# A change to a kernel

A Trainium2 kernel in Tile. Each change is traced through the code before it is run; then its result is given, and at the end why.

## The inputs

From the reference program:

~~~python
D_MODEL = 1024
BATCH = 1
SEQ = 512
DEPTH = 1
MEM_LEN = 256
POOL_WINDOWS = (2, 4, 8, 16)
POOL_GROUPS = 4
POOL_GROUP_DIM = D_MODEL // 8
POOL_DIM = POOL_GROUPS * POOL_GROUP_DIM
MLA_HEADS = 8
QK_NOPE_DIM = 128
QK_ROPE_DIM = 64
V_HEAD_DIM = 128
Q_LORA_RANK = 384
KV_LORA_RANK = 256
MLA_V_DIM = MLA_HEADS * V_HEAD_DIM
ROPE_THETA = 10000.0
Q_BLOCK = 128
XATTN_HEADS = 4
XATTN_HEAD_DIM = 128
XATTN_DIM = XATTN_HEADS * XATTN_HEAD_DIM
N_BRANCHES = 3
IN_SPLIT_SIZES = (POOL_DIM, Q_LORA_RANK, KV_LORA_RANK, QK_ROPE_DIM, XATTN_DIM, N_BRANCHES * D_MODEL)
D_IN = sum(IN_SPLIT_SIZES)
N_GROUPS = 4
EXPERTS_PER_GROUP = 8
N_EXPERTS = N_GROUPS * EXPERTS_PER_GROUP
TOP_K = 2
D_EXPERT = D_MODEL // 4
MOE_BLOCK = 128
RMS_EPS = 1e-6
NEG_INF = -1e30
kernel_name = "hybrid_pool_mla_memxattn_hmoe"
~~~

## The kernel

This version passes the check below. Parts that the changes do not touch are left out, as marked.

~~~python
from contextlib import ExitStack
import numpy as np
import concourse.bass as bass
import concourse.tile as tile
from concourse import mybir
from concourse._compat import with_exitstack
F32 = mybir.dt.float32
F32R = mybir.dt.float32r
BF16 = mybir.dt.bfloat16
I32 = mybir.dt.int32
AF = mybir.ActivationFunctionType
OP = mybir.AluOpType
AX = mybir.AxisListType.X
PSUM = bass.MemoryType.PSUM
DRAM = bass.MemoryType.DRAM
T = 512
D = 1024
MEM = 256
KD = 8
HEADS = 8
XHEADS = 4
WINDOWS = (2, 4, 8, 16)
NG = 4
EPG = 8
NE = 32
DE = 256
CAP = 64
EPS = 1e-6
# ... lines 29 to 36 stand in the diff
    nc = tc.nc
    v, s, g, pe = nc.vector, nc.scalar, nc.gpsimd, nc.tensor
    def pool(name, **kw):
        return tc.tile_pool(name=name, bufs=1, reuse_waits="tile", **kw)
    opened = []
    class Scope:
        def __init__(self, name, **kw):
            self.cm = pool(name, **kw)
            self.p = self.cm.__enter__()
            opened.append(self)
        def close(self):
            self.cm.__exit__(None, None, None)
            opened.remove(self)
    cst = Scope("cst").p
    U = Scope("u").p
    G2s = Scope("g2")
    G2 = G2s.p
    G1s = Scope("g1", side="right")
    G1 = G1s.p
    dram = Scope("dram", space=DRAM).p
    PAs = Scope("pa", space=PSUM)
    PA = PAs.p
    n = [0]
    def nm(b):
        n[0] += 1
        return f"{b}{n[0]}"
    def ut(dt=F32, shape=(128, 512)):
        return U.tile(list(shape), dt, tag="u", name=nm("u"), bufs=25)
    def gt(dt=F32, shape=(128, 512)):
        return G1.tile(list(shape), dt, tag="g", name=nm("g"), bufs=36)
    def mt(dt=F32, shape=(128, 512)):
        return G2.tile(list(shape), dt, tag="m", name=nm("m"), bufs=6)
    def rt(dt=F32, shape=(128, 1024)):
        return U.tile(list(shape), dt, tag="r", name=nm("r"), bufs=3)
# ... lines 71 to 167 stand in the diff
    c1 = 6.28125
    c2 = 2029.0 / 2 ** 20
# ... lines 170 to 177 stand in the diff
        v.scalar_tensor_tensor(t, m, -c1, ang, op0=OP.mult, op1=OP.add)
        v.scalar_tensor_tensor(t, m, -c2, t, op0=OP.mult, op1=OP.add)
        v.scalar_tensor_tensor(t, m, -c3, t, op0=OP.mult, op1=OP.add)
        if quarter:
            g.tensor_scalar(t, t, float(np.pi / 2), 0.0, op0=OP.add, op1=OP.add)
# ... lines 183 to 214 stand in the diff
        v.tensor_tensor(cur[:, :e], cur[:, :e], K[:, C_CNT + 16 * gi:C_CNT + 16 * gi + e], op=OP.mult)
# ... lines 216 to 483 stand in the diff
    L = R1[:, :, 0:36]
    for t in range(4):
        v.scalar_tensor_tensor(L[:, t], lgs[t][:, 0:36], r2[:, t:t + 1], brb, op0=OP.mult, op1=OP.add)
    sm = cst.tile([128, 16, 4], F32, name="sm")
    def bc(x, *shape):
        while len(x.shape) < len(shape):
            x = x.unsqueeze(len(x.shape))
# ... lines 491 to 494 left out
        v.tensor_reduce(mx, x, axis=AX, op=OP.max)
        v.tensor_tensor(tmp, x, bc(mx, 128, 4, w), op=OP.is_equal)
        v.scalar_tensor_tensor(tmp, tmp, -100.0, row(c, w), op0=OP.mult, op1=OP.add)
        v.tensor_reduce(ix, tmp, axis=AX, op=OP.min)
        v.tensor_tensor(dst, tmp, bc(ix, 128, 4, w), op=OP.is_equal)
# ... lines 500 to 510 left out
    A2 = R2[:, :, 96:128]
    t32 = R1[:, :, 64:96]
    first_max(A1, Le, t32, sm[:, 2], sm[:, 3], C_IO32, 32)
    v.scalar_tensor_tensor(Le, A1, NEG, Le, op0=OP.mult, op1=OP.add)
    first_max(A2, Le, t32, sm[:, 4], sm[:, 5], C_IO32, 32)
    Ab = ut(BF16, (128, 4, 32))
    v.tensor_tensor(Ab, A1, A2, op=OP.add)
# ... lines 518 to 525 stand in the diff
    v.tensor_tensor(t4, Lg, bc(sm[:, 0], 128, 4, 4), op=OP.subtract)
    s.activation(t4, t4, AF.Exp)
    v.tensor_reduce(sm[:, 6], t4, axis=AX, op=OP.add)
    v.tensor_tensor(sm[:, 7], sm[:, 4], sm[:, 2], op=OP.subtract)
    s.activation(sm[:, 8], sm[:, 7], AF.Exp)
    v.scalar_tensor_tensor(sm[:, 9], sm[:, 8], 1.0, sm[:, 6], op0=OP.add, op1=OP.mult)
    v.reciprocal(sm[:, 10], sm[:, 9])
# ... lines 533 to 542 left out
    v.scalar_tensor_tensor(Rw, A2, float(T), Rw, op0=OP.mult, op1=OP.add)
# ... lines 544 to 546 left out
        return x.rearrange("p t (a b) -> p t a b", b=2)
    v.tensor_copy(I6[:, :, :, :, 0], pairs(Rw))
    v.tensor_copy(I6[:, :, :, :, 1], pairs(Wd))
    v.tensor_tensor(I6[:, :, :, :, 2], pairs(Wd), I6[:, :, :, :, 1].bitcast(F32), op=OP.subtract)
    v.tensor_copy(INF[:, :, :, 6], bc(tok, 128, 4, 16))
    v.tensor_copy(INF[:, :, :, 7], bc(r2, 128, 4, 16))
    v.tensor_tensor(INF[:, :, :, 8], bc(r2, 128, 4, 16), INF[:, :, :, 7].bitcast(F32), op=OP.subtract)
# ... lines 554 to 563 stand in the diff
    toks = K[:, C_TOKS:C_TOKS + 128].unsqueeze(1).broadcast_to([128, 4, 128])
    def pair(cd, inf, wts, scatter):
        P = ut(F32R, (128, 4, 2, CAP))
        v.tensor_tensor(P, iota, cd.unsqueeze(3).broadcast_to([128, 4, 2, CAP]), op=OP.is_equal)
        P2 = P.rearrange("p t a b -> p t (a b)")
        ips = bank(PC, "inf", 1, (128, 10))
        for t in range(4):
# ... lines 571 to 594 left out
        gu = bank(PC, "gu", 1)
# ... lines 596 to 602 left out
        tp = bank(PC, "at", 1, (128, 2, 128))
# ... lines 604 to 622 left out
        yh, yl = rt(F32R), rt(F32R)
        for hf in range(2):
            hs = slice(hf * 512, (hf + 1) * 512)
# ... lines 626 to 629 left out
        PT = ut(F32R, (128, 4, 128))
        v.tensor_tensor(PT, toks, tk.unsqueeze(2).broadcast_to([128, 4, 128]), op=OP.is_equal)
        for t in range(4):
            for hf in range(2):
                hs = slice(hf * 512, (hf + 1) * 512)
                cb = bank(PC, "cb", 1)
                pe.matmul(cb, lhsT=PT[:, t], rhs=yh[:, hs], start=True, stop=False)
                pe.matmul(cb, lhsT=PT[:, t], rhs=yl[:, hs], start=False, stop=True)
                dst = ACC[:, t].rearrange("p a b -> p (a b)")[:, hs]
                v.tensor_tensor(dst, dst, cb, op=OP.add)
    NP = NE // 2
    for p in range(NP):
# ... lines 642 to 648 stand in the diff
                    yt = rt()
                    nc.sync.dma_start(yt, Y[b * T + t * 128:b * T + (t + 1) * 128])
                    dst = ACC[:, t].rearrange("p a b -> p (a b)")
                    g.tensor_tensor(dst, dst, yt, op=OP.add)
    with tc.If(nc.values_load(flag[0:1, 0:1], min_val=0, max_val=1) > 0):
        cdd = dram.tile([NP, 128, 4, 2], F32, name="cdd")
        ind = dram.tile([NP, 128, 4, 10], F32, name="ind")
# ... lines 656 to 658 left out
        with tc.For_i(0, NP, 1) as p:
# ... lines 660 to 666 left out
            for b in range(2):
                gu = W1.tile([128, KD, 2 * DE], F32, tag="gua", name=nm("gu"), bufs=3)
                wd = W1.tile([128, 2, D], F32, tag="wda", name=nm("wd"), bufs=3)
                src = a["w_e"].rearrange("(q two) p f -> q two p f", two=2)[bass.ds(p, 1), b].rearrange("a p f -> p (a f)")
# ... lines 671 to 682 left out
        s.activation(junk, x, AF.Square, accum_out=fs[:, 2 * t:2 * t + 1])
# ... lines 684 to 686 left out
    while opened:
        opened[-1].close()
def score_blocks(t, i):
    b = t[:, 128 * i:128 * i + 128]
    return bass.AP(tensor=b.tensor, offset=b.offset, ap=[list(b.ap[0]), [384, i + 1], [1, 128]])
def layout(i):
    f = lambda x: np.ascontiguousarray(x)
    c = np.zeros((128, C_END), np.float32)
# ... lines 695 to 702 stand in the diff
    c[:, C_IO4:C_IO4 + 4] = np.arange(4)
    c[:, C_IO32:C_IO32 + 32] = np.arange(32)
    c[:, C_TOKID:C_TOKID + 4] = ar[:, None] + 128 * np.arange(4)
    half = np.arange(0, 64, 2, dtype=np.float32) / np.float32(64)
    invf = np.float32(1.0) / (np.float32(10000.0) ** half).astype(np.float32)
    c[:, C_INVF] = np.tile(invf, 4)
    c[:, C_SGN] = np.tile(np.repeat(np.array([-1.0, 1.0]), 32), 2)
    for gi, w in enumerate(WINDOWS):
        c[:, C_CNT + 16 * gi:C_CNT + 16 * (gi + 1)] = np.float32(w) / np.minimum(np.arange(16) + 1, w).astype(np.float32)
    def cols(x, m):
        return x.reshape(m, 128).T
    p = np.concatenate([cols(i["mix_norm_g"], 8), cols(i["mem_norm_g"], 8), cols(i["q_norm_g"], 3), cols(i["kv_norm_g"], 2),
                        cols(i["pool_scale"], 4), cols(i["gate_b"], 24), cols(i["ffn_norm_g"], 8)], axis=1)
    def ktile(w):
        return w.reshape(-1, 128, w.shape[1]).transpose(1, 0, 2)
    def mtiles(w, m):
        k = w.shape[0] // 128
        return f(w.reshape(k, 128, m, 128).transpose(2, 1, 0, 3).reshape(m, 128, k * 128))
    w = i["w_in"][0]
# ... lines 722 to 728 stand in the diff
    gu = gu.transpose(0, 2, 1, 3).reshape(NE, 128, 4096)
# ... lines 730 to 735 stand in the diff
        "positions": f(i["positions"].reshape(1, T)),
        "w_in": mtiles(order, 38),
# ... lines 738 to 746 stand in the diff
        "w_r": f(np.concatenate([ktile(i["w_router_group"][0]), ktile(i["w_router_expert"][0])], axis=2)),
        "b_r": f(np.concatenate([i["b_router_group"][0], i["b_router_expert"][0]]).reshape(1, 36)),
        "w_e": f(np.concatenate([gu, wd], axis=2)),
        "final_g": f(i["final_norm_g"].reshape(1, D)),
    }
def kernel(**inputs):
    import concourse.bacc as bacc
# ... lines 754 to 762 left out
~~~

## The check

Each version is built for the chip and then run in the instruction-level simulator with its race detector on. The run must end, and the outputs must be finite and agree with the reference within bounds. A version can fail by a data race, a semaphore race, a deadlock, NaN or inf, wrong values, a read of memory that it has not written, or a refusal by the build. The simulator fills memory that was never written with NaN and refuses most reads of bytes that still belong to an earlier tile. Tile gives a tile its slot at its first write; tiles of one tag take their slots in the order in which the code first writes them, while other ready work may be reordered; a deadlock over slots is found when the kernel is built. The race detector takes semaphore waits and drains, with what follows from them, as order. Queue order serves between TensorE's matmuls and transposes, except in the row-tile case below; on another engine it does not order a compute instruction's write after an earlier compute instruction's read, whatever the distance. It also counts as data races, when nothing orders them, two engines on one PSUM bank and 32-partition quadrant, reads included; two matmuls from different row tiles of one tiling mode into one bank and quadrant; and two Pool instructions in which different Q7 cores both read or both write the same 16 partitions, the cores being counted from each operand's start partition. A wait on an engine's compute instruction covers its earlier compute instructions. Most reads of SBUF or PSUM bytes last written under another tensor's name are refused, padding included.

## Change 1, to the kernel above

~~~diff
--- before.py
+++ after.py
@@ -29,8 +29,9 @@
 BIG = 1024.0
 NEG = -1e30
 PE_PAIRS = 4
-C_IDENT, C_ONES, C_MASK, C_TRI, C_IOTA1, C_TOKS = 0, 128, 256, 384, 512, 640
-C_IO4, C_IO32, C_TOKID, C_TILE, C_INVF, C_SGN, C_CNT, C_END = 768, 772, 804, 808, 812, 813, 814, 878
+C_IDENT, C_ONES, C_IOTA1, C_TOKS, C_IO4, C_IO32 = 0, 128, 256, 384, 512, 516
+C_TOKID, C_TILE, C_INVF, C_SGN, C_CNT, C_END = 548, 552, 556, 557, 558, 622
+B_IDENT, B_ONES, B_MASK, B_TRI = 0, 128, 256, 384
 P_MIX, P_MEM, P_Q, P_KV, P_PS, P_GB, P_FFN, P_END = 0, 8, 16, 19, 21, 25, 49, 57
 @with_exitstack
 def trunk_and_moe(ctx, tc, a, out):
@@ -71,97 +72,179 @@
     def bank(p, tag, bufs, shape=(128, 512)):
         return p.tile(list(shape), F32, tag=tag, name=nm(tag), bufs=bufs)
     def mmb():
-        return bank(PA, "mm", 3)
+        return bank(PA, "mm", 4)
     K = cst.tile([128, C_END], F32, name="K")
-    nc.sync.dma_start(K, a["consts"])
     PR = cst.tile([128, P_END], F32, name="PR")
-    nc.sync.dma_start(PR, a["params"])
     KB = cst.tile([128, 512], BF16, name="KB")
     ident = K[:, C_IDENT:C_IDENT + 128]
     ones = K[:, C_ONES:C_ONES + 128]
     eps = cst.tile([128, 1], F32, name="eps")
-    g.memset(eps, EPS)
     wr = cst.tile([128, KD, 36], F32, name="wr")
     brb = cst.tile([128, 36], F32, name="brb")
+    sync = nc.sync
     def sub_lo(lo, x, hi, eng):
         eng.tensor_tensor(lo, x, hi.bitcast(F32), op=OP.subtract)
-    def split(hi, lo, x, eng=None):
-        s.copy(hi, x)
-        sub_lo(lo, x, hi, eng or v)
-    wcount = [0]
-    def wload(src, cols):
-        raw = rt()
-        nc.sync.dma_start(raw[:, :cols], src)
-        hi = G2.tile([128, 1024], F32R, tag="wh", name=nm("wh"), bufs=2)
-        lo = G2.tile([128, 1024], F32R, tag="wl", name=nm("wl"), bufs=2)
-        s.copy(hi[:, :cols], raw[:, :cols])
-        wcount[0] += 1
-        sub_lo(lo[:, :cols], raw[:, :cols], hi[:, :cols], g if wcount[0] % 2 else v)
-        return hi, lo
+    def split(hi, lo, x, eng=None, scale=None):
+        if scale is None:
+            s.copy(hi, x)
+            sub_lo(lo, x, hi, eng or v)
+        else:
+            s.activation(hi, x, AF.Copy, scale=scale)
+            v.scalar_tensor_tensor(lo, x, scale, hi.bitcast(F32), op0=OP.mult, op1=OP.subtract)
+    def rsqrt(dst, ms, inv):
+        s.activation(dst, ms, AF.Sqrt, bias=eps[:, 0:1], scale=inv)
+        v.reciprocal(dst, dst)
+    chunks = [("w_in", c, 1024) for c in range(6)]
+    chunks += [("pool_w", None, 512)] + [("w_in", c, 1024) for c in range(6, 10)]
+    chunks += [("w_mk", c, 1024) for c in range(4)] + [("w_mv", c, 1024) for c in range(4)]
+    chunks += [("w_in", c, 1024) for c in range(10, 14)]
+    chunks += [("w_in", 14 + b * 8 + d, 1024) for b in (1, 0, 2) for d in range(KD)]
+    chunks += [("w_bpm", d, 1024) for d in range(KD)]
+    chunks += [("w_r_", 0, 384), ("w_v", 0, 512), ("w_qk", 0, 640)]
+    for h in range(HEADS):
+        if h + 1 < HEADS:
+            chunks.append(("w_qk", h + 1, 640))
+        if h < 6:
+            chunks.append(("w_v", (h + 1) // 2, 512) if h % 2 else ("w_r_", h // 2 + 1, 384))
+    chunks += [("w_bl", d, 1024) for d in range(KD)] + [("w_o", d, 1024) for d in range(KD)]
+    LD = 3
+    class Stream:
+        raw, done, at = {}, {}, 0
+        nload = nsplit = 0
+        def load(self, upto):
+            while self.nload < min(upto, len(chunks)):
+                name, i, cols = chunks[self.nload]
+                r = rt()
+                sync.dma_start(r[:, :cols], a[name] if i is None else a[name][i])
+                self.raw[self.nload] = r
+                self.nload += 1
+        def split(self, upto):
+            while self.nsplit < min(upto, len(chunks)):
+                c = self.nsplit
+                cols = chunks[c][2]
+                r = self.raw.pop(c)
+                hi = G2.tile([128, 1024], F32R, tag="wh", name=nm("wh"), bufs=3)
+                lo = G2.tile([128, 1024], F32R, tag="wl", name=nm("wl"), bufs=3)
+                s.copy(hi[:, :cols], r[:, :cols])
+                sub_lo(lo[:, :cols], r[:, :cols], hi[:, :cols], v if c % 3 == 0 else g)
+                self.done[c] = (hi, lo)
+                self.nsplit += 1
+        def use(self, name, i, ahead=1):
+            c = self.at
+            assert chunks[c][:2] == (name, i), (chunks[c], name, i)
+            self.at += 1
+            self.split(c + 1 + ahead)
+            self.load(self.nsplit + LD)
+            return self.done.pop(c)
+    WS = Stream()
     def mm3(ps, terms, start=True, stop=True):
         m = len(terms)
         for i, (lh, ll, rh, rl) in enumerate(terms):
             pe.matmul(ps, lhsT=lh, rhs=rh, start=start and i == 0, stop=False)
             pe.matmul(ps, lhsT=lh, rhs=rl, start=False, stop=False)
+        for i, (lh, ll, rh, rl) in enumerate(terms):
             pe.matmul(ps, lhsT=ll, rhs=rh, start=False, stop=stop and i == m - 1)
-    def rsqrt(dst, ms, inv):
-        s.activation(dst, ms, AF.Sqrt, bias=eps[:, 0:1], scale=inv)
-        v.reciprocal(dst, dst)
-    xh, xl, sqs = [], [], []
-    acc = None
+    def kterms(w, rhs, n=KD, base=0):
+        return [(w[0][:, (base + k) * 128:(base + k + 1) * 128], w[1][:, (base + k) * 128:(base + k + 1) * 128], rhs[k][0], rhs[k][1])
+                for k in range(n)]
+    late = []
+    def defer(n, f):
+        late.append([n, f])
+    def tick():
+        for e in late:
+            e[0] -= 1
+        for e in [e for e in late if e[0] <= 0]:
+            late.remove(e)
+            e[1]()
+    order = tc.manual_schedule()
+    order.__enter__()
+    sync.dma_start(PR, a["params"])
+    g.memset(eps, EPS)
+    xs, acc, acc2 = [], None, None
+    sqs = []
     for k in range(KD):
         xr = mt()
-        nc.sync.dma_start(xr, a["xT"][:, k])
+        sync.dma_start(xr, a["xT"][:, k])
+        if k == 0:
+            WS.load(1)
+        if k == 4:
+            WS.load(2)
         h, l = ut(F32R), ut(F32R)
         gk = PR[:, P_MIX + k:P_MIX + k + 1]
-        s.activation(h, xr, AF.Copy, scale=gk)
-        v.scalar_tensor_tensor(l, xr, gk, h.bitcast(F32), op0=OP.mult, op1=OP.subtract)
+        split(h, l, xr, scale=gk)
+        if k == 0:
+            WS.split(1)
+        xs.append((h, l))
         sq = gt()
-        s.activation(sq, xr, AF.Square)
-        if acc is None:
-            acc = sq
+        if k % 2:
+            s.activation(sq, xr, AF.Square)
+            if acc is None:
+                acc = sq
+            else:
+                v.tensor_tensor(acc, acc, sq, op=OP.add)
         else:
-            v.tensor_tensor(acc, acc, sq, op=OP.add)
-        xh.append(h)
-        xl.append(l)
-    ps = bank(PA, "st", 1)
-    pe.matmul(ps, lhsT=ones, rhs=acc, start=True, stop=True)
+            g.tensor_tensor(sq, xr, xr, op=OP.mult)
+            if acc2 is None:
+                acc2 = sq
+            else:
+                sqs.append(sq)
+    sync.dma_start(K, a["consts"])
+    for sq in sqs:
+        v.tensor_tensor(acc2, acc2, sq, op=OP.add)
+    v.tensor_tensor(acc, acc, acc2, op=OP.add)
     rx = gt()
-    rsqrt(rx, ps, 1.0 / D)
-    s.copy(KB[:, 0:512], K[:, 0:512])
-    nc.sync.dma_start(wr, a["w_r"])
-    nc.sync.dma_start(brb, a["b_r"].broadcast_to([128, 36]))
+    def unit(name, i, rhs):
+        w = WS.use(name, i)
+        ps = mmb()
+        mm3(ps, kterms(w, rhs))
+        tick()
+        return ps
     def inproj(c):
-        hi, lo = wload(a["w_in"][c], 1024)
-        ps = mmb()
-        mm3(ps, [(hi[:, k * 128:(k + 1) * 128], lo[:, k * 128:(k + 1) * 128], xh[k], xl[k]) for k in range(KD)])
-        return ps
-    def scaled(c, alloc):
-        ps = inproj(c)
+        return unit("w_in", c, xs)
+    def scaled(ps, alloc, eng=None):
         z = alloc()
         v.tensor_tensor(z, ps, rx, op=OP.mult)
         return z
-    def latent(cs, gcol):
-        zs = [scaled(c, gt) for c in cs]
-        st = bank(PA, "st", 1)
-        for i, z in enumerate(zs):
-            sq = mt()
-            s.activation(sq, z, AF.Square)
-            pe.matmul(st, lhsT=ones, rhs=sq, start=i == 0, stop=i == len(zs) - 1)
+    def latent_start(pss):
+        zs = [scaled(ps, gt) for ps in pss]
+        sq = []
+        for z in zs:
+            q = mt()
+            s.activation(q, z, AF.Square)
+            sq.append(q)
+        return zs, sq
+    def latent_end(st, gcol, res):
+        zs, sq = st
+        ps = mmb()
+        for i, q in enumerate(sq):
+            pe.matmul(ps, lhsT=ones, rhs=q, start=i == 0, stop=i == len(sq) - 1)
         r = mt()
-        rsqrt(r, st, 1.0 / (128 * len(zs)))
-        res = []
+        rsqrt(r, ps, 1.0 / (128 * len(zs)))
         for i, z in enumerate(zs):
             v.scalar_tensor_tensor(z, z, PR[:, gcol + i:gcol + i + 1], r, op0=OP.mult, op1=OP.mult)
             h, l = gt(F32R), gt(F32R)
             split(h, l, z, g)
             res.append((h, l))
-        return res
-    ckv = latent((0, 1), P_KV)
-    cq = latent((2, 3, 4), P_Q)
+    p0 = inproj(0)
+    p1 = inproj(1)
+    ps = mmb()
+    pe.matmul(ps, lhsT=ones, rhs=acc, start=True, stop=True)
+    rsqrt(rx, ps, 1.0 / D)
+    kb = mt()
+    sync.dma_start(kb, a["consts_b"])
+    s.copy(KB, kb)
+    sync.dma_start(wr, a["w_r"])
+    sync.dma_start(brb, a["b_r"].broadcast_to([128, 36]))
+    ckv, cq = [], []
+    p2 = inproj(2)
+    lkv = latent_start((p0, p1))
+    p3 = inproj(3)
+    p4 = inproj(4)
+    latent_end(lkv, P_KV, ckv)
+    lq = latent_start((p2, p3, p4))
     pos = mt(I32)
-    nc.sync.dma_start(pos, a["positions"].broadcast_to([128, T]))
-    ang = mt()
+    sync.dma_start(pos, a["positions"].broadcast_to([128, T]))
+    ang = gt()
     v.tensor_copy(ang, pos)
     v.tensor_scalar(ang, ang, K[:, C_INVF:C_INVF + 1], None, op0=OP.mult)
     TWO_PI = 2.0 * np.pi
@@ -170,8 +253,9 @@
     c3 = float(TWO_PI - c1 - c2)
     MAGIC = 12582912.0
     PI_LO = 3.1415925
+    sgn = K[:, C_SGN:C_SGN + 1]
     tabs = []
-    for quarter in (1, 0):
+    def table(quarter):
         t, m = gt(), mt()
         g.tensor_scalar(m, ang, 1.0 / TWO_PI, 0.25 * quarter, op0=OP.mult, op1=OP.add)
         g.tensor_scalar(m, m, MAGIC, -MAGIC, op0=OP.add, op1=OP.add)
@@ -183,32 +267,49 @@
         g.tensor_scalar(t, t, PI_LO, -PI_LO, op0=OP.min, op1=OP.max)
         s.activation(t, t, AF.Sin)
         tabs.append(t)
+    table(1)
+    table(0)
     cos, sin = tabs
-    sgn = K[:, C_SGN:C_SGN + 1]
     v.tensor_scalar(sin, sin, sgn, None, op0=OP.mult)
-    def rope(x, src):
-        b = mt()
+    def rope_a(src):
+        x, b = mt(), mt()
         for q in range(4):
             o = (q ^ 1) * 32
             s.copy(b[q * 32:(q + 1) * 32], src[o:o + 32])
         v.tensor_tensor(x, src, cos, op=OP.mult)
         g.tensor_tensor(b, b, sin, op=OP.mult)
         g.tensor_tensor(x, x, b, op=OP.add)
-    kr = scaled(5, mt)
-    krr = mt()
-    rope(krr, kr)
+        return x
+    p5 = inproj(5)
+    latent_end(lq, P_Q, cq)
+    kr = scaled(p5, mt)
     K2, kl = gt(F32R), gt(F32R)
-    split(K2, kl, krr)
-    pw = wload(a["pool_w"], 512)
-    yp = []
+    split(K2, kl, rope_a(kr))
+    ms = []
+    macc = [None]
+    def mem_prep(k2):
+        mr = mt(F32, (128, 2, MEM))
+        sync.dma_start(mr, a["memT"][:, 2 * k2:2 * k2 + 2])
+        h, l = ut(F32R, (128, 2, MEM)), ut(F32R, (128, 2, MEM))
+        for j in range(2):
+            split(h[:, j], l[:, j], mr[:, j], scale=PR[:, P_MEM + 2 * k2 + j:P_MEM + 2 * k2 + j + 1])
+            ms.append((h[:, j], l[:, j]))
+        sq = mt()
+        s.activation(sq, mr.rearrange("p a b -> p (a b)"), AF.Square)
+        if macc[0] is None:
+            macc[0] = sq
+        else:
+            g.tensor_tensor(macc[0], macc[0], sq, op=OP.add)
+    yp = [None] * 4
+    pw = WS.use("pool_w", None)
     for gi, w in enumerate(WINDOWS):
-        u = scaled(6 + gi, mt)
+        u = scaled(inproj(6 + gi), mt)
         cur = u
         d = 1
         while d < w:
             nx = mt()
-            g.tensor_tensor(nx[:, d:], cur[:, d:], cur[:, :T - d], op=OP.add)
-            v.tensor_copy(nx[:, :d], cur[:, :d])
+            v.tensor_tensor(nx[:, d:], cur[:, d:], cur[:, :T - d], op=OP.add)
+            g.tensor_copy(nx[:, :d], cur[:, :d])
             cur = nx
             d *= 2
         e = w - 1
@@ -216,268 +317,414 @@
         v.scalar_tensor_tensor(cur, cur, 1.0 / w, u, op0=OP.mult, op1=OP.subtract)
         h, l = mt(F32R), mt(F32R)
         split(h, l, cur, g)
-        ps = mmb()
-        sl = slice(gi * 128, (gi + 1) * 128)
-        mm3(ps, [(pw[0][:, sl], pw[1][:, sl], h, l)])
-        sc = PR[:, P_PS + gi:P_PS + gi + 1]
-        h, l = gt(F32R), gt(F32R)
-        s.activation(h, ps, AF.Copy, scale=sc)
-        v.scalar_tensor_tensor(l, ps, sc, h.bitcast(F32), op0=OP.mult, op1=OP.subtract)
-        yp.append((h, l))
-    mh, ml = [], []
-    acc = None
-    for k2 in range(4):
-        mr = mt(F32, (128, 2, MEM))
-        nc.sync.dma_start(mr, a["memT"][:, 2 * k2:2 * k2 + 2])
-        h, l = gt(F32R, (128, 2, MEM)), gt(F32R, (128, 2, MEM))
+        def mix(gi=gi, h=h, l=l):
+            ps = mmb()
+            sl = slice(gi * 128, (gi + 1) * 128)
+            mm3(ps, [(pw[0][:, sl], pw[1][:, sl], h, l)])
+            yh, yl = gt(F32R), gt(F32R)
+            split(yh, yl, ps, scale=PR[:, P_PS + gi:P_PS + gi + 1])
+            yp[gi] = (yh, yl)
+        defer(1, mix)
+        mem_prep(gi)
+    g.tensor_tensor(macc[0][:, :MEM], macc[0][:, :MEM], macc[0][:, MEM:], op=OP.add)
+    rm = gt()
+    rmp = cst.tile([128, 2], F32, name="rmp")
+    def mem_norm():
+        st = mmb()
+        pe.matmul(st[:, :MEM], lhsT=ones, rhs=macc[0][:, :MEM], start=True, stop=True)
+        rsqrt(rm[:, :MEM], st[:, :MEM], 1.0 / D)
+        st = mmb()
         for j in range(2):
-            gk = PR[:, P_MEM + 2 * k2 + j:P_MEM + 2 * k2 + j + 1]
-            s.activation(h[:, j], mr[:, j], AF.Copy, scale=gk)
-            v.scalar_tensor_tensor(l[:, j], mr[:, j], gk, h[:, j].bitcast(F32), op0=OP.mult, op1=OP.subtract)
-            mh.append(h[:, j])
-            ml.append(l[:, j])
-        sq = mt()
-        s.activation(sq, mr.rearrange("p a b -> p (a b)"), AF.Square)
-        if acc is None:
-            acc = sq
-        else:
-            g.tensor_tensor(acc, acc, sq, op=OP.add)
-    g.tensor_tensor(acc[:, :MEM], acc[:, :MEM], acc[:, MEM:], op=OP.add)
-    st = bank(PA, "st", 1)
-    pe.matmul(st[:, :MEM], lhsT=ones, rhs=acc[:, :MEM], start=True, stop=True)
-    rm = gt()
-    rsqrt(rm[:, :MEM], st[:, :MEM], 1.0 / D)
-    rmp = cst.tile([128, 2], F32, name="rmp")
-    st = bank(PA, "st", 1)
-    for j in range(2):
-        pe.matmul(st[:, j:j + 1], lhsT=acc[:, j * 128:(j + 1) * 128], rhs=ones[:, 0:1], start=True, stop=True)
-    rsqrt(rmp, st[:, 0:2], 1.0 / D)
+            pe.matmul(st[:, j:j + 1], lhsT=macc[0][:, j * 128:(j + 1) * 128], rhs=ones[:, 0:1], start=True, stop=True)
+        rsqrt(rmp, st[:, 0:2], 1.0 / D)
     km = []
     for h_ in range(XHEADS):
-        hi, lo = wload(a["w_mk"][h_], 1024)
+        w = WS.use("w_mk", h_)
         ps = mmb()
-        mm3(ps[:, :MEM], [(hi[:, k * 128:(k + 1) * 128], lo[:, k * 128:(k + 1) * 128], mh[k], ml[k]) for k in range(KD)])
+        mm3(ps[:, :MEM], kterms(w, ms))
+        if h_ == 0:
+            tick()
+            mem_norm()
         t = mt()
         v.tensor_tensor(t[:, :MEM], ps[:, :MEM], rm[:, :MEM], op=OP.mult)
         kk = gt(F32R)
-        s.copy(kk[:, :MEM], t[:, :MEM])
-        sub_lo(kk[:, MEM:], t[:, :MEM], kk[:, :MEM], v)
+        split(kk[:, :MEM], kk[:, MEM:], t[:, :MEM])
         km.append(kk)
     vps = [mmb(), mmb()]
     for c in range(4):
-        hi, lo = wload(a["w_mv"][c], 1024)
+        w = WS.use("w_mv", c)
         for j in range(2):
             js = slice(j * 128, (j + 1) * 128)
-            mm3(vps[j], [(mh[2 * c + i][:, js], ml[2 * c + i][:, js], hi[:, i * 512:(i + 1) * 512], lo[:, i * 512:(i + 1) * 512])
+            mm3(vps[j], [(ms[2 * c + i][0][:, js], ms[2 * c + i][1][:, js], w[0][:, i * 512:(i + 1) * 512], w[1][:, i * 512:(i + 1) * 512])
                          for i in range(2)], start=c == 0, stop=c == 3)
     vm = []
     for j in range(2):
         h, l = gt(F32R), gt(F32R)
-        s.activation(h, vps[j], AF.Copy, scale=rmp[:, j:j + 1])
-        v.scalar_tensor_tensor(l, vps[j], rmp[:, j:j + 1], h.bitcast(F32), op0=OP.mult, op1=OP.subtract)
+        split(h, l, vps[j], scale=rmp[:, j:j + 1])
         vm.append((h, l))
-    def softmax(S, w, scale):
+    xq = []
+    for h_ in range(XHEADS):
+        z = scaled(inproj(10 + h_), mt)
+        h, l = ut(F32R), ut(F32R)
+        split(h, l, z, scale=128.0 ** -0.5)
+        xq.append((h, l))
+    def softmax(S, w):
         st4 = cst.tile([128, 4], F32, tag="st4", name=nm("st4"), bufs=6)
-        v.reduce_max(st4[:, 0:1], S[:, :w], axis=AX)
-        v.tensor_scalar(st4[:, 1:2], st4[:, 0:1], -scale, None, op0=OP.mult)
+        v.reduce_max(st4[:, 0:1], S[:, :w], axis=AX, negate=True)
         P = mt()
-        s.activation(P[:, :w], S[:, :w], AF.Exp, bias=st4[:, 1:2], scale=scale, accum_out=st4[:, 2:3])
-        v.reciprocal(st4[:, 3:4], st4[:, 2:3])
-        g.tensor_scalar(P[:, :w], P[:, :w], st4[:, 3:4], 1.0, op0=OP.mult, op1=OP.mult)
-        return P
+        s.activation(P[:, :w], S[:, :w], AF.Exp, bias=st4[:, 0:1], accum_out=st4[:, 1:2])
+        def finish():
+            v.reciprocal(st4[:, 2:3], st4[:, 1:2])
+            g.tensor_scalar(P[:, :w], P[:, :w], st4[:, 2:3], 1.0, op0=OP.mult, op1=OP.mult)
+        return P, finish
     def ptile():
-        return G2.tile([128, 1664], F32R, tag="pt", name=nm("pt"), bufs=3)
+        return G2.tile([128, 1664], F32R, tag="pt", name=nm("pt"), bufs=2)
+    G1big = cst.tile([128, KD, T], F32, tag="acc", name="g1big", bufs=1)
+    gates = [[None] * KD for _ in range(3)]
+    gext = []
+    def gate_alloc(b, d):
+        if b == 1:
+            return G1big[:, d]
+        if b == 0 or d == 0:
+            return ut()
+        if d <= 5:
+            return gt()
+        if not gext:
+            gext.append(ptile())
+        return gext[0][:, (d - 6) * 512:(d - 5) * 512].bitcast(F32)
+    sig = []
+    def gate_units():
+        for b in (1, 0, 2):
+            for d in range(KD):
+                w = WS.use("w_in", 14 + b * 8 + d)
+                ps = mmb()
+                tm = kterms(w, xs)
+                for k, (lh, ll, rh, rl) in enumerate(tm):
+                    pe.matmul(ps, lhsT=lh, rhs=rh, start=k == 0, stop=False)
+                    pe.matmul(ps, lhsT=lh, rhs=rl, start=False, stop=False)
+                    if k == 5:
+                        yield
+                for k, (lh, ll, rh, rl) in enumerate(tm):
+                    pe.matmul(ps, lhsT=ll, rhs=rh, start=False, stop=k == KD - 1)
+                t = gate_alloc(b, d)
+                v.tensor_tensor(t, ps, rx, op=OP.mult)
+                gates[b][d] = t
+                c = P_GB + b * 8 + d
+                f = (lambda t=t, c=c: s.activation(t, t, AF.Sigmoid, bias=PR[:, c:c + 1]))
+                if sig is not None and mem_busy[0]:
+                    sig.append(f)
+                else:
+                    f()
+                yield
+    mem_busy = [True]
+    GU = gate_units()
+    def fill():
+        next(GU, None)
+        tick()
+    zero = rt()
+    g.memset(zero, 0.0)
+    Y = dram.tile([2 * T, D], F32, name="Y")
+    for i in range(8):
+        sync.dma_start(Y[i * 128:(i + 1) * 128], zero)
     ym = []
     for h_ in range(XHEADS):
-        z = scaled(10 + h_, mt)
-        qh, ql = gt(F32R), gt(F32R)
-        split(qh, ql, z, g)
+        qh, ql = xq[h_]
         ph, pl = ptile(), ptile()
+        Ps = []
         for i in range(4):
             S = bank(PA, "s", 2)
             qs = slice(i * 128, (i + 1) * 128)
             mm3(S[:, :MEM], [(qh[:, qs], ql[:, qs], km[h_][:, :MEM], km[h_][:, MEM:])])
-            P = softmax(S, MEM, 128.0 ** -0.5)
+            P, fin = softmax(S, MEM)
+            Ps.append(P)
+            defer(1, fin)
+            if i % 2:
+                fill()
+        for i in range(4):
+            qs = slice(i * 128, (i + 1) * 128)
             tp = bank(PA, "tp", 2, (128, 4, 128))
             for j in range(2):
-                pe.transpose(tp[:, j], P[:, j * 128:(j + 1) * 128], ident)
+                pe.transpose(tp[:, j], Ps[i][:, j * 128:(j + 1) * 128], ident)
             dh = ph[:, :1024].rearrange("p (j q) -> p j q", j=2)[:, :, qs]
             dl = pl[:, :1024].rearrange("p (j q) -> p j q", j=2)[:, :, qs]
-            s.copy(dh, tp[:, 0:2])
-            sub_lo(dl, tp[:, 0:2], dh, v)
+            split(dh, dl, tp[:, 0:2])
+            if i % 2:
+                fill()
         ps = mmb()
         hs = slice(h_ * 128, (h_ + 1) * 128)
         mm3(ps, [(vm[j][0][:, hs], vm[j][1][:, hs], ph[:, j * T:(j + 1) * T], pl[:, j * T:(j + 1) * T]) for j in range(2)])
         h, l = gt(F32R), gt(F32R)
         split(h, l, ps)
         ym.append((h, l))
-    zero = rt()
-    g.memset(zero, 0.0)
-    Y = dram.tile([2 * T, D], F32, name="Y")
-    for i in range(8):
-        nc.sync.dma_start(Y[i * 128:(i + 1) * 128], zero)
-    G1big = cst.tile([128, KD, T], F32, tag="acc", name="g1big", bufs=1)
-    gates = [[None] * KD for _ in range(3)]
-    for b in (0, 2, 1):
-        for d in range(KD):
-            if b == 1:
-                t = G1big[:, d]
-            elif b == 2 and d >= 1:
-                t = gt()
-            else:
-                t = ut()
-            ps = inproj(14 + b * 8 + d)
-            v.tensor_tensor(t, ps, rx, op=OP.mult)
-            c = P_GB + b * 8 + d
-            s.activation(t, t, AF.Sigmoid, bias=PR[:, c:c + 1])
-            gates[b][d] = t
-    part = []
+        fill()
+    mem_busy[0] = False
+    for f in sig:
+        f()
+    for _ in GU:
+        tick()
+    part = gates[0]
     for d in range(KD):
-        hi, lo = wload(a["w_bpm"][d], 1024)
+        w = WS.use("w_bpm", d)
         res = []
         for j, y in enumerate((yp, ym)):
             ps = mmb()
-            mm3(ps, [(hi[:, (4 * j + k) * 128:(4 * j + k + 1) * 128], lo[:, (4 * j + k) * 128:(4 * j + k + 1) * 128], y[k][0], y[k][1])
-                     for k in range(4)])
+            mm3(ps, kterms(w, y, 4, 4 * j))
             res.append(ps)
-        p = ut()
-        v.tensor_tensor(p, res[0], gates[0][d], op=OP.mult)
-        t = mt()
-        v.tensor_tensor(t, res[1], gates[2][d], op=OP.mult)
-        g.tensor_tensor(p, p, t, op=OP.add)
-        part.append(p)
+        v.tensor_tensor(part[d], res[0], part[d], op=OP.mult)
+        v.tensor_tensor(gates[2][d], res[1], gates[2][d], op=OP.mult)
+        g.tensor_tensor(part[d], part[d], gates[2][d], op=OP.add)
+        gates[2][d] = None
     scale = 192.0 ** -0.5
-    yb = []
-    for hp in range(HEADS // 2):
-        wq = wload(a["w_uqn"][hp], 768)
-        wq2 = wload(a["w_uqr"][hp], 384)
-        wkv = wload(a["w_ukv"][hp], 1024)
+    Q2, V, QK, PT, yb = {}, {}, {}, {}, [None] * HEADS
+    def proj_r(p):
+        w = WS.use("w_r_", p)
         ps = mmb()
-        mm3(ps, [(wq2[0][:, k * 128:(k + 1) * 128], wq2[1][:, k * 128:(k + 1) * 128], cq[k][0], cq[k][1]) for k in range(3)])
-        x = mt()
-        rope(x, ps)
-        Q2 = [ut(F32R), ut(F32R)]
-        s.copy(Q2[0][0:64], x[0:64])
-        s.copy(Q2[1][64:128], x[64:128])
-        v.tensor_tensor(Q2[0][64:128], x[0:64], Q2[0][0:64].bitcast(F32), op=OP.subtract)
-        v.tensor_tensor(Q2[1][0:64], x[64:128], Q2[1][64:128].bitcast(F32), op=OP.subtract)
-        vh, vl = [], []
-        for t2 in range(2):
-            ps = mmb().rearrange("p (a b) -> p a b", a=2)
-            for i in range(2):
-                ts_ = slice((2 * t2 + i) * 128, (2 * t2 + i + 1) * 128)
-                mm3(ps[:, i], [(ckv[k][0][:, ts_], ckv[k][1][:, ts_],
-                                wkv[0][:, 512 + k * 256:512 + (k + 1) * 256], wkv[1][:, 512 + k * 256:512 + (k + 1) * 256])
-                               for k in range(2)])
-            h, l = ut(F32R, (128, 2, 256)), ut(F32R, (128, 2, 256))
-            split(h, l, ps)
-            vh += [h[:, 0], h[:, 1]]
-            vl += [l[:, 0], l[:, 1]]
-        for hh in range(2):
-            ps = mmb()
-            mm3(ps, [(wq[0][:, (hh * 3 + k) * 128:(hh * 3 + k + 1) * 128], wq[1][:, (hh * 3 + k) * 128:(hh * 3 + k + 1) * 128],
-                      cq[k][0], cq[k][1]) for k in range(3)])
-            qh, ql = gt(F32R), gt(F32R)
-            split(qh, ql, ps)
-            ps = mmb()
-            mm3(ps, [(wkv[0][:, (hh * 2 + k) * 128:(hh * 2 + k + 1) * 128], wkv[1][:, (hh * 2 + k) * 128:(hh * 2 + k + 1) * 128],
-                      ckv[k][0], ckv[k][1]) for k in range(2)])
-            kh, kl_ = gt(F32R), gt(F32R)
-            split(kh, kl_, ps)
-            ph, pl = ptile(), ptile()
-            rb = slice(hh * 64, hh * 64 + 64)
-            for i in range(4):
-                w = (i + 1) * 128
-                qs = slice(i * 128, (i + 1) * 128)
-                S = bank(PA, "s", 2)
-                mm3(S[:, :w], [(qh[:, qs], ql[:, qs], kh[:, :w], kl_[:, :w])], stop=False)
-                pe.matmul(S[:, :w], lhsT=Q2[hh][:, qs], rhs=K2[:, :w], start=False, stop=False)
-                pe.matmul(S[:, :w], lhsT=Q2[hh][rb, qs], rhs=kl[rb, :w], start=False, stop=False)
-                pe.matmul(S[:, i * 128:w], lhsT=KB[:, 0:128], rhs=KB[:, C_MASK:C_MASK + 128], start=False, stop=True)
-                P = softmax(S, w, scale)
-                tp = bank(PA, "tp", 2, (128, 4, 128))
-                for j in range(i + 1):
-                    pe.transpose(tp[:, j], P[:, j * 128:(j + 1) * 128], ident)
-                dh = score_blocks(ph, i)
-                s.copy(dh, tp[:, :i + 1])
-                sub_lo(score_blocks(pl, i), tp[:, :i + 1], dh, v)
-            ps = mmb()
-            hs = slice(hh * 128, (hh + 1) * 128)
-            for j in range(4):
-                o = 512 * j
-                wd_ = T - j * 128
-                mm3(ps[:, j * 128:], [(vh[j][:, hs], vl[j][:, hs], ph[:, o:o + wd_], pl[:, o:o + wd_])], start=j == 0, stop=j == 3)
-            h, l = gt(F32R), gt(F32R)
-            split(h, l, ps)
-            yb.append((h, l))
+        mm3(ps, kterms(w, cq, 3))
+        x, b = mt(), mt()
+        for q in range(4):
+            o = (q ^ 1) * 32
+            s.copy(b[q * 32:(q + 1) * 32], ps[o:o + 32])
+        v.tensor_tensor(x, ps, cos, op=OP.mult)
+        g.tensor_tensor(b, b, sin, op=OP.mult)
+        g.tensor_tensor(x, x, b, op=OP.add)
+        Q2[p] = [gt(F32R), gt(F32R)]
+        def rest():
+            A, B = Q2[p]
+            s.activation(A[0:64], x[0:64], AF.Copy, scale=scale)
+            s.activation(B[64:128], x[64:128], AF.Copy, scale=scale)
+            v.scalar_tensor_tensor(A[64:128], x[0:64], scale, A[0:64].bitcast(F32), op0=OP.mult, op1=OP.subtract)
+            v.scalar_tensor_tensor(B[0:64], x[64:128], scale, B[64:128].bitcast(F32), op0=OP.mult, op1=OP.subtract)
+        defer(3, rest)
+    def proj_v(p, half, w):
+        if half == 0:
+            V[p] = []
+        ps = mmb().rearrange("p (a b) -> p a b", a=2)
+        for i in range(2):
+            ts_ = slice((2 * half + i) * 128, (2 * half + i + 1) * 128)
+            mm3(ps[:, i], [(ckv[k][0][:, ts_], ckv[k][1][:, ts_], w[0][:, k * 256:(k + 1) * 256], w[1][:, k * 256:(k + 1) * 256])
+                           for k in range(2)])
+        h, l = ut(F32R, (128, 2, 256)), ut(F32R, (128, 2, 256))
+        split(h, l, ps)
+        V[p] += [(h[:, 0], l[:, 0]), (h[:, 1], l[:, 1])]
+    def proj_q(h_):
+        w = WS.use("w_qk", h_)
+        ps = mmb()
+        mm3(ps, kterms(w, cq, 3))
+        qh, ql = ut(F32R), ut(F32R)
+        split(qh, ql, ps, scale=scale)
+        QK[h_] = [qh, ql, w]
+    def proj_k(h_):
+        w = QK[h_].pop()
+        ps = mmb()
+        mm3(ps, kterms(w, ckv, 2, 3))
+        kh, kl_ = ut(F32R), ut(F32R)
+        split(kh, kl_, ps)
+        QK[h_] += [kh, kl_]
+    def scores(h_, i):
+        qh, ql, kh, kl_ = QK[h_]
+        A = Q2[h_ // 2][h_ % 2]
+        rb = slice((h_ % 2) * 64, (h_ % 2) * 64 + 64)
+        w = (i + 1) * 128
+        qs = slice(i * 128, w)
+        S = bank(PA, "s", 2)
+        mm3(S[:, :w], [(qh[:, qs], ql[:, qs], kh[:, :w], kl_[:, :w])], stop=False)
+        pe.matmul(S[:, :w], lhsT=A[:, qs], rhs=K2[:, :w], start=False, stop=False)
+        pe.matmul(S[:, :w], lhsT=A[rb, qs], rhs=kl[rb, :w], start=False, stop=False)
+        pe.matmul(S[:, i * 128:w], lhsT=KB[:, 0:128], rhs=KB[:, B_MASK:B_MASK + 128], start=False, stop=True)
+        P, fin = softmax(S, w)
+        PT[h_, i] = P
+        defer(1, fin)
+    def trans(h_, i):
+        P = PT.pop((h_, i))
+        if i == 3:
+            PT[h_] = (ptile(), ptile())
+        ph, pl = PT[h_]
+        tp = bank(PA, "tp", 2, (128, 4, 128))
+        for j in range(i + 1):
+            pe.transpose(tp[:, j], P[:, j * 128:(j + 1) * 128], ident)
+        split(score_blocks(ph, i), score_blocks(pl, i), tp[:, :i + 1])
+    def mix_v(h_):
+        ph, pl = PT.pop(h_)
+        vv = V[h_ // 2]
+        ps = mmb()
+        hs = slice((h_ % 2) * 128, (h_ % 2) * 128 + 128)
+        for j in range(4):
+            o, wd_ = 512 * j, T - j * 128
+            mm3(ps[:, j * 128:], [(vv[j][0][:, hs], vv[j][1][:, hs], ph[:, o:o + wd_], pl[:, o:o + wd_])], start=j == 0, stop=j == 3)
+        h, l = gt(F32R), gt(F32R)
+        split(h, l, ps)
+        yb[h_] = (h, l)
+    proj_r(0)
+    tick()
+    w = WS.use("w_v", 0)
+    proj_v(0, 0, w)
+    tick()
+    proj_v(0, 1, w)
+    tick()
+    proj_q(0)
+    tick()
+    proj_k(0)
+    tick()
+    bl = {}
+    def lat(d, ks, stop=False):
+        if d not in bl:
+            bl[d] = (WS.use("w_bl", d, 0 if d == 2 else 1), mmb())
+        w, ps = bl[d]
+        tm = [(w[0][:, k * 128:(k + 1) * 128], w[1][:, k * 128:(k + 1) * 128], yb[k][0], yb[k][1]) for k in ks]
+        mm3(ps, tm, start=ks[0] == 0, stop=stop)
+    for h_ in range(HEADS):
+        last = h_ == HEADS - 1
+        scores(h_, 3)
+        tick()
+        if h_:
+            trans(h_ - 1, 0)
+        if last:
+            lat(0, [0, 1, 2, 3])
+        else:
+            proj_q(h_ + 1)
+        tick()
+        if h_:
+            mix_v(h_ - 1)
+            tick()
+        scores(h_, 2)
+        tick()
+        if last:
+            lat(0, [4, 5])
+        else:
+            proj_k(h_ + 1)
+        tick()
+        trans(h_, 3)
+        scores(h_, 1)
+        tick()
+        if last:
+            lat(0, [6])
+            lat(1, [0, 1])
+        elif h_ < 6:
+            p = h_ // 2 + 1
+            if h_ % 2:
+                w = WS.use("w_v", p)
+                proj_v(p, 0, w)
+            else:
+                proj_r(p)
+        tick()
+        trans(h_, 2)
+        scores(h_, 0)
+        tick()
+        if last:
+            lat(1, [2, 3, 4])
+        elif h_ < 6 and h_ % 2:
+            proj_v(p, 1, w)
+        tick()
+        trans(h_, 1)
+    tick()
+    lat(1, [5, 6])
+    trans(7, 0)
+    lat(2, [0, 1, 2])
+    mix_v(7)
+    lat(2, [3, 4, 5, 6])
     merged = []
-    ex = [ptile(), ptile()]
-    for d in range(KD):
-        hi, lo = wload(a["w_bl"][d], 1024)
-        ps = mmb()
-        mm3(ps, [(hi[:, k * 128:(k + 1) * 128], lo[:, k * 128:(k + 1) * 128], yb[k][0], yb[k][1]) for k in range(KD)])
+    mx = []
+    def merge(d):
+        ps = bl[d][1]
         t = mt()
         v.tensor_tensor(t, ps, G1big[:, d], op=OP.mult)
         g.tensor_tensor(t, t, part[d], op=OP.add)
         if d < 4:
             h, l = ut(F32R), ut(F32R)
         elif d == 4:
-            h, l = mt(F32R), mt(F32R)
+            h, l = ut(F32R), mt(F32R)
         else:
-            h, l = (e[:, (d - 5) * 512:(d - 4) * 512] for e in ex)
+            if not mx:
+                mx.extend([ptile(), ptile()])
+            h, l = (e[:, (d - 5) * 512:(d - 4) * 512] for e in mx)
         split(h, l, t)
         merged.append((h, l))
+    for d in range(3):
+        lat(d, [7], stop=True)
+        if d == 0:
+            WS.split(WS.at + 1)
+        merge(d)
+    for d in range(3, KD):
+        lat(d, list(range(KD)), stop=True)
+        merge(d)
     G1s.close()
-    PAs.close()
-    PBs = Scope("pb", space=PSUM)
-    PB = PBs.p
     W1 = Scope("w1", side="right").p
+    W = {}
     def load_expert(e):
         p, q, b = (W1, "a", 3) if e % 5 < 3 else (W2, "b", 2)
         gu = p.tile([128, KD, 2 * DE], F32, tag="gu" + q, name=nm("gu"), bufs=b)
         wd = p.tile([128, 2, D], F32, tag="wd" + q, name=nm("wd"), bufs=b)
-        nc.sync.dma_start(gu, a["w_e"][e, :, 0:4096].rearrange("p (k f) -> p k f", k=KD))
-        nc.sync.dma_start(wd, a["w_e"][e, :, 4096:6144].rearrange("p (k f) -> p k f", k=2))
-        return gu, wd
-    ACC = cst.tile([128, 4, KD, 128], F32, tag="acc", name="ACC", bufs=1)
-    lgs = [bank(PB, "lg", 4, (128, 64)) for _ in range(4)]
+        sync.dma_start(gu, a["w_e"][e, :, 0:4096].rearrange("p (k f) -> p k f", k=KD))
+        sync.dma_start(wd, a["w_e"][e, :, 4096:6144].rearrange("p (k f) -> p k f", k=2))
+        W[e] = (gu, wd)
     X2 = []
     ssum = None
-    for d in range(KD):
-        hi, lo = wload(a["w_o"][d], 1024)
-        xr = mt()
-        nc.sync.dma_start(xr, a["xT"][:, d])
-        ps = bank(PB, "mm", 2)
-        mm3(ps, [(hi[:, k * 128:(k + 1) * 128], lo[:, k * 128:(k + 1) * 128], merged[k][0], merged[k][1]) for k in range(KD)])
-        v.tensor_tensor(xr, ps, xr, op=OP.add)
-        xg = mt()
-        s.activation(xg, xr, AF.Copy, scale=PR[:, P_FFN + d:P_FFN + d + 1])
-        sq = mt()
-        s.activation(sq, xr, AF.Square)
-        if ssum is None:
-            ssum = sq
+    def o_unit(d, ks):
+        if d not in bl:
+            bl[d] = (WS.use("w_o", d), (mmb() if d < 2 else bank(PB, "mm", 2)))
+        w, ps = bl[d]
+        tm = kterms(w, merged)
+        if ks == 0:
+            for k in range(5):
+                pe.matmul(ps, lhsT=tm[k][0], rhs=tm[k][2], start=k == 0, stop=False)
+                pe.matmul(ps, lhsT=tm[k][0], rhs=tm[k][3], start=False, stop=False)
         else:
-            g.tensor_tensor(ssum, ssum, sq, op=OP.add)
+            for k in range(5, KD):
+                pe.matmul(ps, lhsT=tm[k][0], rhs=tm[k][2], start=False, stop=False)
+                pe.matmul(ps, lhsT=tm[k][0], rhs=tm[k][3], start=False, stop=False)
+            for k in range(KD):
+                pe.matmul(ps, lhsT=tm[k][1], rhs=tm[k][2], start=False, stop=k == KD - 1)
+    def o_post(d, xr, xg):
         for t in range(4):
             pe.matmul(lgs[t][:, 0:36], lhsT=xg[:, t * 128:(t + 1) * 128], rhs=wr[:, d], start=d == 0, stop=d == KD - 1)
-        tp = bank(PB, "tr", 2, (128, 4, 128))
-        for t in range(4):
-            pe.transpose(tp[:, t], xr[:, t * 128:(t + 1) * 128], ident)
-        s.copy(ACC[:, :, d], tp)
         tp = bank(PB, "tr", 2, (128, 4, 128))
         for t in range(4):
             pe.transpose(tp[:, t], xg[:, t * 128:(t + 1) * 128], ident)
         h, l = ut(F32R, (128, 4, 128)), ut(F32R, (128, 4, 128))
         split(h, l, tp)
         X2.append((h, l))
-    W = {}
-    st = bank(PB, "mm", 2)
+        tp = bank(PB, "tr", 2, (128, 4, 128))
+        for t in range(4):
+            pe.transpose(tp[:, t], xr[:, t * 128:(t + 1) * 128], ident)
+        s.copy(ACC[:, :, d], tp)
+    bl.clear()
+    ACC = cst.tile([128, 4, KD, 128], F32, tag="acc", name="ACC", bufs=1)
+    PAs.close()
+    PBs = Scope("pb", space=PSUM)
+    PB = PBs.p
+    mmb = lambda: bank(PB, "mm", 2)
+    lgs = [bank(PB, "lg", 4, (128, 64)) for _ in range(4)]
+    pend = None
+    for d in range(KD):
+        xr = mt()
+        sync.dma_start(xr, a["xT"][:, d])
+        o_unit(d, 0)
+        if pend:
+            o_post(*pend)
+        o_unit(d, 1)
+        v.tensor_tensor(xr, bl[d][1], xr, op=OP.add)
+        xg = mt()
+        s.activation(xg, xr, AF.Copy, scale=PR[:, P_FFN + d:P_FFN + d + 1])
+        sq = mt()
+        if d == KD - 1:
+            s.activation(sq, xr, AF.Square)
+        else:
+            g.tensor_tensor(sq, xr, xr, op=OP.mult)
+        if ssum is None:
+            ssum = sq
+        else:
+            (v if d == KD - 1 else g).tensor_tensor(ssum, ssum, sq, op=OP.add)
+        pend = (d, xr, xg)
+        if 1 <= d <= 3:
+            load_expert(d - 1)
+    o_post(*pend)
+    st = mmb()
     for t in range(4):
         pe.matmul(st[:, t:t + 1], lhsT=ssum[:, t * 128:(t + 1) * 128], rhs=ones[:, 0:1], start=True, stop=True)
     G2s.close()
     W2 = Scope("w2").p
-    for e in range(5):
-        W[e] = load_expert(e)
+    load_expert(3)
+    load_expert(4)
     r2 = cst.tile([128, 4], F32, name="r2")
     rsqrt(r2, st[:, 0:4], 1.0 / D)
     R1 = ut(F32, (128, 4, 128))
@@ -518,8 +765,8 @@
     cps = bank(PB, "mm", 2, (128, 4, 32))
     for t in range(4):
         for j in range(t):
-            pe.matmul(cps[:, t], lhsT=KB[:, C_ONES:C_ONES + 128], rhs=Ab[:, j], start=j == 0, stop=False)
-        pe.matmul(cps[:, t], lhsT=KB[:, C_TRI:C_TRI + 128], rhs=Ab[:, t], start=t == 0, stop=True)
+            pe.matmul(cps[:, t], lhsT=KB[:, B_ONES:B_ONES + 128], rhs=Ab[:, j], start=j == 0, stop=False)
+        pe.matmul(cps[:, t], lhsT=KB[:, B_TRI:B_TRI + 128], rhs=Ab[:, t], start=t == 0, stop=True)
     code = cst.tile([128, 4, NE], F32, name="code")
     v.scalar_tensor_tensor(code, cps, 1.0, Ab, op0=OP.add, op1=OP.mult)
     t4 = R1[:, :, 36:40]
@@ -554,10 +801,11 @@
     v.tensor_copy(INF[:, :, :, 9], bc(tok, 128, 4, 16))
     mps = bank(PB, "mm", 2, (128, 32))
     for t in range(4):
-        pe.matmul(mps, lhsT=KB[:, C_ONES:C_ONES + 128], rhs=Ab[:, t], start=t == 0, stop=t == 3)
+        pe.matmul(mps, lhsT=KB[:, B_ONES:B_ONES + 128], rhs=Ab[:, t], start=t == 0, stop=t == 3)
     v.reduce_max(sm[:, 13, 0:1], mps, axis=AX)
     flag = cst.tile([128, 1], I32, name="flag")
     v.tensor_scalar(flag, sm[:, 13, 0:1], float(CAP), None, op0=OP.is_gt)
+    order.__exit__(None, None, None)
     PBs.close()
     PC = Scope("pc", space=PSUM).p
     iota = K[:, C_IOTA1:C_IOTA1 + 128].rearrange("p (a b) -> p a b", a=2).unsqueeze(1).broadcast_to([128, 4, 2, CAP])
@@ -642,7 +890,7 @@
         pair(code[:, :, 2 * p:2 * p + 2], INF[:, :, p], [W.pop(2 * p), W.pop(2 * p + 1)], p < NP - PE_PAIRS)
         for e in (2 * p + 5, 2 * p + 6):
             if e < NE:
-                W[e] = load_expert(e)
+                load_expert(e)
         if p == NP - PE_PAIRS:
             for t in range(4):
                 for b in range(2):
@@ -695,8 +943,8 @@
     ar = np.arange(128)
     c[:, C_IDENT:C_IDENT + 128] = np.eye(128)
     c[:, C_ONES:C_ONES + 128] = 1.0
-    c[:, C_MASK:C_MASK + 128] = np.where(ar[None, :] > ar[:, None], NEG, 0.0)
-    c[:, C_TRI:C_TRI + 128] = ar[:, None] < ar[None, :]
+    b = np.concatenate([np.eye(128), np.ones((128, 128)), np.where(ar[None, :] > ar[:, None], NEG, 0.0),
+                        ar[:, None] < ar[None, :]], axis=1).astype(np.float32)
     c[:, C_IOTA1:C_IOTA1 + 128] = np.tile(np.arange(1, CAP + 1), 2)
     c[:, C_TOKS:C_TOKS + 128] = np.arange(128)
     c[:, C_TILE:C_TILE + 4] = 128 * np.arange(4)
@@ -722,7 +970,8 @@
     rope = w[:, 1152:1216]
     order = np.concatenate([w[:, 896:1152], w[:, 512:896], rope, rope, w[:, 0:512], w[:, 1216:]], axis=1)
     wq = i["w_uq"][0].reshape(3, 128, 4, 2, 192)
-    wuk = i["w_uk"][0].reshape(2, 128, 4, 2, 128).transpose(2, 1, 3, 0, 4).reshape(4, 128, 512)
+    wqn = wq[..., :128].transpose(2, 3, 1, 0, 4).reshape(HEADS, 128, 384)
+    wuk = i["w_uk"][0].reshape(2, 128, HEADS, 128).transpose(2, 1, 0, 3).reshape(HEADS, 128, 256)
     wuv = i["w_uv"][0].reshape(2, 128, 4, 256).transpose(2, 1, 0, 3).reshape(4, 128, 512)
     wmk = i["w_mem_kv"][0]
     gu = np.concatenate([i["w_gate_e"][0].reshape(NE, KD, 128, DE), i["w_up_e"][0].reshape(NE, KD, 128, DE)], axis=3)
@@ -730,6 +979,7 @@
     wd = i["w_down_e"][0].reshape(NE, 2, 128, D).transpose(0, 2, 1, 3).reshape(NE, 128, 2048)
     return {
         "consts": c,
+        "consts_b": f(b),
         "params": f(p),
         "xT": f(i["x"][0].T.reshape(KD, 128, T).transpose(1, 0, 2)),
         "memT": f(i["mem"][0].T.reshape(KD, 128, MEM).transpose(1, 0, 2)),
@@ -738,9 +988,9 @@
         "pool_w": f(i["pool_w"][0].transpose(1, 0, 2).reshape(128, 512)),
         "w_mk": mtiles(wmk[:, :512], 4),
         "w_mv": f(wmk[:, 512:].reshape(4, 2, 128, 512).transpose(0, 2, 1, 3).reshape(4, 128, 1024)),
-        "w_uqn": f(wq[..., :128].transpose(2, 1, 3, 0, 4).reshape(4, 128, 768)),
-        "w_uqr": f(wq[..., 128:].transpose(2, 1, 0, 3, 4).reshape(4, 128, 384)),
-        "w_ukv": f(np.concatenate([wuk, wuv], axis=2)),
+        "w_qk": f(np.concatenate([wqn, wuk], axis=2)),
+        "w_r_": f(wq[..., 128:].transpose(2, 1, 0, 3, 4).reshape(4, 128, 384)),
+        "w_v": f(wuv),
         "w_bpm": f(np.concatenate([mtiles(i["w_br_pool"][0], 8), mtiles(i["w_br_mem"][0], 8)], axis=2)),
         "w_bl": mtiles(i["w_br_mla"][0], 8),
         "w_o": mtiles(i["w_out"][0], 8),
~~~

### Trace

1. Inventory, in diff order.
- Constants: K shrinks from 878 to 622 columns. The mask and triangle move to `consts_b`, indexed by `B_*`.
- `mm` goes from 3 to 4 banks and `st` disappears.
- `wload` becomes `Stream`, using tag `r` (3 slots) and `wh`/`wl` (2 to 3 slots). `mm3` is reordered and `tc.manual_schedule()` opened.
- Norms, latents, rope and pool are re-sequenced with `defer`/`tick`.
- Memory attention is interleaved with the gates. `pt` goes from 3 to 2.
- MLA is split into `proj_*`, `scores`, `trans`, `mix_v` and `lat`.
- The `w_o` loop is pipelined and expert loads moved up.
- The layout gains `w_qk`, `w_r_` and `w_v`.

2. Constants. IOTA1 is 256..383, TOKS 384..511, IO4 512..515, IO32 516..547, TOKID 548..551, TILE 552..555, INVF 556, SGN 557, CNT 558..621, END 622. There is no overlap. `b` holds eye, ones, mask and triangle at 0, 128, 256, 384, matching `B_*`. `s.copy(KB, kb)` writes all 512 columns before the first KB matmul. K is loaded before `lhsT=ones`, PR before the first scaled split, and `eps` before the first Sqrt.

3. PSUM. PA holds mm 4 + s 2 + tp 2 = 8 banks. At `inproj(2)`, p0, p1, the statistics bank and p2 make 4. `latent_start` then reads p0 and p1; p2, p3, p4 plus the `latent_end` bank are again 4. At the tail, `bl[0..2]` plus `mix_v(7)` are 4. PB holds lg 4 + mm 2 + tr 2 = 8.

4. Do reordered groups lose partial sums? The Trainium skill (PSUM) says a first matmul clears bits over its bank and quadrants, and data stays. `vps`, `bl` and `lgs` keep open groups in separate banks. `proj_v` finishes half 0 before half 1 starts. `lat` starts only when `ks[0] == 0`: for d=0 the lists are 0-3, 4-5, 6, 7; for d=1: 0-1, 2-4, 5-6, 7; for d=2: 0-2, 3-6, 7. Each k appears once.

5. Stream order. Chunks 0-5 are w_in, 6 pool, 7-10 w_in, 11-14 mk, 15-18 mv, 19-22 w_in, 23 onward gates in order 1, 0, 2. In MLA, odd h uses `w_v` (h+1)//2 = h//2+1 and even h uses `w_r_` h//2+1. The assert agrees.

6. `wh`/`wl`, 3 slots. `pw` (chunk 6) lives until the tick at `w_mk` 0; at `use(11)` the live ones are 6, 11, 12. At the tail, w_bl 0, 1, 2 fill three; `use(...,2)` has ahead 0, and `WS.split(WS.at + 1)` follows `lat(0, [7])`, the last read of w_bl 0.

7. Tag `r`, 3 slots, looks dangerous. `use(c)` splits through c+1 and then loads through c+4, leaving three unsplit raws. At `zero = rt()`, after chunk 22, raws 24, 25, 26 occupy every slot, so `g.memset(zero, 0.0)` waits for raw 24. Is its reader behind that memset? Chunk 24 is split at the first `fill()`: `s.copy`, then `v if c % 3 == 0 else g`. Since 24 % 3 = 0, both readers are on ScalarE and VectorE. Before them stand only two score tiles: PE matmuls, `reduce_max`, Exp. The `fin` operations on g come after, in `tick()`. Raw 24's DMA precedes the Y DMAs on sync. The engine queues therefore form no cycle. Load 27 follows the Y stores and takes a freed slot. What remains is whether the manual schedule needs each slot free in global code order; the printed lines do not say.

8. Tag `m`, 6 slots. Pool peak: macc, u, cur, h, l = 5, then macc, h, l, mr, sq = 5. The previous h, l are consumed by `mix` inside `inproj`'s tick, before u. Memory heads: four P. MLA peak after `proj_r`: P(h,2), P(h,1), x, b = 4. In the output loop: merged low, ssum, old xr and xg, new xr = 5; after `o_post`, xg and sq bring it back to 5.

9. Tag `u`, 25 slots. xs 16 + mem 8 = 24; xs 16 + xq 8 = 24. Gates: xs 16 + branch 0's 8 + one = 25. MLA: at most part 8 + V 8 + QK 8 = 24. Output: at most merged 9 + X2 16 = 25. It fits exactly.

10. Tag `g`, 36 slots. The persistent ones are rx, ckv 4, cq 6, cos, sin, K2, kl = 15. With yp 8, vm 4, ym 8 the last head reaches 35. After vm dies: 15+8+8+5 gates = 36. MLA: at most 14 + Q2 4 + yb 16 = 34.

11. Tag `pt`, 2 slots. `gext` first appears at branch 2, d=6. Twenty fills run only ten gate units, so memory heads are over. `mix_v(h_-1)` precedes `trans(h_, 3)`. `mx` follows `mix_v(7)`. Block i=3 ends at column 384+1152+128 = 1664, inside the tile.

12. Deferred work before its readers? `rest` runs at the third tick, before `scores(0, 3)`; in the loop it finishes within the same h. Each `fin` runs at the next tick, before its transpose. `sig` is flushed before `w_bpm`; `yp[3]` is set at `w_mk` 0.

13. Values. Scores drop the Exp scale, but nope q, rope q and xq carry it, and the bias is the negated maximum. High and low halves use the same product. `w_qk` gives q 0..383 and k 384..639, read with `base=3`. A and B keep high and low halves on the sides that `rb` expects; their two SBUF inputs start in one quadrant, as the Trainium skill (VectorE) advises.

14. Space. U 63488, G2 12288+24576+13312 = 50176, G1 73728: sum 187392 bytes. The change against before is +8192 -6656 -1024 = +512. Visible constants come to about 22.5 KB, and a routing table left out may add 2560, near 212500 against about 212,800. Some allocations are in lines left out, so the total stays open but appears to fit.

15. Closures: `mmb` is rebound in the same function; `PB`, `lgs` and `W2` are set before use; experts 0-2 use W1 only, after `G1s.close()`. ACC's first write follows G1big's last read in `merge`.

16. Weighing. The riskiest access is `g.memset(zero, 0.0)` with all `r` slots held. It is closed per queue by `v if c % 3 == 0 else g` with c = 24. Should slots need freeing in global code order, the build would find a deadlock there. Space is the lesser doubt. The other counts fit their limits, several exactly, so a pass is forecast.

Verdict before the run: it passes the check (chance of passing: 66 in 100).

### Result

The version passed the check.

## Why change 1 passed

A near version deadlocked:

~~~text
DeadlockException: Deadlock detected!
Tile r794_3823 (needed by I-3824, InstDMACopy from kernel.py::118) is waiting for a slot of tag 'r' of pool 'u' (bufs=3); all of that tag's slots are held by r738_3563, r768_3687, r784_3767.
Tile wh792_3819 (needed by I-3821, InstTensorCopy from kernel.py::128) is waiting for a slot of tag 'wh' of pool 'g2' (bufs=3); all of that tag's slots are held by wh736_3559, wh766_3683, wh782_3763.
If the tiles on a line above must be live at the same time, raise bufs= for their tag or give some of them another tag.
  line 1007, in kernel: with tile.TileContext(nc) as tc:
~~~

From that version to this one:

~~~diff
--- before.py
+++ after.py
@@ -569,5 +569,5 @@
     def lat(d, ks, stop=False):
         if d not in bl:
-            bl[d] = (WS.use("w_bl", d), mmb())
+            bl[d] = (WS.use("w_bl", d, 0 if d == 2 else 1), mmb())
         w, ps = bl[d]
         tm = [(w[0][:, k * 128:(k + 1) * 128], w[1][:, k * 128:(k + 1) * 128], yb[k][0], yb[k][1]) for k in ks]
@@ -642,4 +642,6 @@
     for d in range(3):
         lat(d, [7], stop=True)
+        if d == 0:
+            WS.split(WS.at + 1)
         merge(d)
     for d in range(3, KD):
~~~

The tightest place is the MLA tail, where `w_bl` 0, 1 and 2 are all unfinished and hold all three `wh` and all three `wl` slots. Each waits for `lat(d, [7], stop=True)`, which reads `yb[7]` from `mix_v(7)`.

With the default `ahead=1`, the near version's `WS.use("w_bl", 2)` also split `w_bl` 3. Its `s.copy(hi[:, :cols], r[:, :cols])` needed a fourth `wh` tile. The message shows this: wh792 waits for an InstTensorCopy while wh736, wh766 and wh782 hold the slots. The holders are likely `w_bl` 0, 1 and 2. The same call loads `w_bl` 6, likely r794, while raws 3, 4 and 5 fill tag `r`; raw 3 is released only by the blocked split.

Under `tc.manual_schedule()` the blocked copy stands on ScalarE ahead of `mix_v(7)`'s `split(h, l, ps)`. So `yb[7]`, and with it the last read of `w_bl` 0, likely never comes.

Here `0 if d == 2 else 1` makes that call neither split nor load, since `w_bl` 2 is already split and 3 to 5 are already loaded. `WS.split(WS.at + 1)` takes `w_bl` 3 only after `lat(0, [7], stop=True)`, the last read of `w_bl` 0. The slot rule is from the message; the order is from the code.

On a chip. No chip run of this version is shown, and a pass in the simulator leaves that open.

The trace in hindsight. The forecast was right. Step 6 decided it: it counted three live `w_bl` pairs, noted that ahead is 0, and placed `WS.split(WS.at + 1)` after the last read of `w_bl` 0. It did not follow what `ahead=1` would do on ScalarE, and step 16 ranked the `zero` memset as riskier. Step 7 and step 16 left open whether a slot must be freed in global code order. The result settles it for this case: the memset precedes raw 24's split in the code, and the build found no deadlock. Step 14 rested partly on left-out allocations; the pass settles that the space fits.

To carry over. When a weight prefetch runs under a fixed issue order, count the live tiles at each prefetch. Where all slots are held, check that at least one holder's last read does not depend on work queued behind the prefetching copy on the same engine.
